# A change to a kernel

A Trainium2 kernel in raw Bass. Each change is traced through the code before it is run; then its result is given, and at the end why.

## The inputs

From the reference program:

~~~python
D_MODEL = 1024
BATCH = 1
SEQ = 1024
DEPTH = 1
DEC_BATCH = 8
DEC_SEQ = 1
PAST_LEN = 8192
PAGE_SIZE = 128
GDN_HEAD_DIM = 128
GDN_WIDTH = D_MODEL // 2
GDN_HEADS = GDN_WIDTH // GDN_HEAD_DIM
GDN_CHUNK = 64
CONV_WIDTH = 4
S5_CH_PER_GROUP = 16
S5_WIDTH = D_MODEL - GDN_WIDTH
S5_GROUPS = S5_WIDTH // S5_CH_PER_GROUP
S5_STATE = 64
MIX_WIDTH = GDN_WIDTH + S5_WIDTH
QKV_WIDTH = 3 * GDN_WIDTH
IN_COLS = QKV_WIDTH + GDN_WIDTH + 2 * GDN_HEADS + S5_WIDTH
N_EXPERTS = 16
N_EXPERT_GROUPS = 4
EXPERTS_PER_GROUP = N_EXPERTS // N_EXPERT_GROUPS
TOP_K = 2
D_EXPERT = 256
NORM_EPS = 1e-6
kernel_name = 'hymba_gdn_s5_grouped_moe_step'
~~~

The reference program's inputs, by name, type and shape:

~~~text
x_prompt: float32 [1, 1024, 1024]
x_sample: float32 [8, 1, 1024]
c_prompt: float32 [1, 1024]
c_sample: float32 [8, 1024]
state_conv: float32 [1, 8, 3, 1536]
state_gdn: float32 [1, 8, 4, 128, 128]
state_s5_re: float32 [1, 8, 32, 64]
state_s5_im: float32 [1, 8, 32, 64]
norm1_g: float32 [1, 1024]
norm2_g: float32 [1, 1024]
w_ada: float32 [1, 1024, 6144]
b_ada: float32 [1, 6144]
w_in: float32 [1, 1024, 2568]
conv_w: float32 [1, 4, 1536]
a_log: float32 [1, 4]
dt_bias: float32 [1, 4]
gdn_norm_g: float32 [1, 128]
s5_lambda_re: float32 [1, 32, 64]
s5_lambda_im: float32 [1, 32, 64]
s5_log_dt: float32 [1, 32]
s5_b_re: float32 [1, 32, 64, 16]
s5_b_im: float32 [1, 32, 64, 16]
s5_c_re: float32 [1, 32, 16, 64]
s5_c_im: float32 [1, 32, 16, 64]
s5_d: float32 [1, 512]
s5_glu_w: float32 [1, 512, 512]
s5_glu_b: float32 [1, 512]
s5_norm_g: float32 [1, 512]
w_out: float32 [1, 1024, 1024]
w_router: float32 [1024, 16]
b_router: float32 [16]
w_gate: float32 [1, 16, 1024, 256]
w_up: float32 [1, 16, 1024, 256]
w_down: float32 [1, 16, 256, 1024]
final_g: float32 [1024]
~~~

## The kernel

This version passes the check below. Parts that the changes do not touch are left out, as marked.

~~~python
from contextlib import ExitStack
import concourse.bass as bass
from concourse import mybir
ALU = mybir.AluOpType
ACT = mybir.ActivationFunctionType
AX = mybir.AxisListType
F32 = mybir.dt.float32
I32 = mybir.dt.int32
U32 = mybir.dt.uint32
P = 128
D = 1024
KD = D // P
SEQ = 1024
NT = SEQ // P
DEC = 8
T = SEQ + DEC
HEADS = 4
GW = 512
# ... lines 19 to 22 left out
CH = 16
ST = 64
LAGS = 8
NCH = SEQ // LAGS
EXPERTS = 16
# ... lines 28 to 33 left out
        self.sem, self.at, self.n = sem, at, 0
    def did(self, ins, name=None):
        ins.then_inc(self.sem, 1)
        self.n += 1
        if name is not None:
            self.at[name] = self.n
    def wait(self, eng, name):
        eng.wait_ge(self.sem, self.at.get(name, 1))
    def drain(self, eng):
        if self.n:
            eng.wait_ge(self.sem, self.n)
def emit(nc, A, O, marks):
    ctx = ExitStack()
    def sem(name):
        return ctx.enter_context(nc.semaphore(name))
    def steps(name):
        return Steps(sem(name), marks.setdefault(name, {}))
    def dram(name, shape, dt=F32):
        return nc.dram_tensor(name, shape, dt, kind="Internal").ap()
    with ctx:
        sb = lambda name, shape, dt=F32: ctx.enter_context(nc.sbuf_tensor(name, shape, dt))
        ps = [ctx.enter_context(nc.psum_tensor(f"bank{i}", [P, 512], F32)) for i in range(8)]
# ... lines 56 to 63 left out
        def bc(ap, shape, axis=2):
            return ap.unsqueeze(axis).to_broadcast(shape)
# ... lines 66 to 81 left out
        fsb = lambda name, shape, dt=F32: front.enter_context(nc.sbuf_tensor(name, shape, dt))
        loads1, x_land = sem("loads1"), sem("x_land")
        ada_land = [sem(f"ada_land{q}") for q in range(4)]
        pe, act, dve, pool = steps("s1_pe"), steps("s1_act"), steps("s1_dve"), steps("s1_pool")
        ada_in = fsb("ada_in", [P, 4, KD, 512])
        X = fsb("X", [P, 9, D])
# ... lines 88 to 96 left out
        def load_rows(eng, some, at):
            for v, n in some:
                eng.dma_start(vrow[at:at + n, :], v.rearrange("(m p) -> m p", p=P)).then_inc(loads1, 16)
                at += n
        with nc.Block() as block:
# ... lines 102 to 113 left out
            def _(a):
# ... lines 115 to 117 left out
                a.dma_start(X[:, 0:NT, :], A["x_prompt"][0].rearrange("(i p) d -> p i d", p=P)).then_inc(x_land, 16)
                a.dma_start(X[0:DEC, NT, :], A["x_sample"].rearrange("b o d -> (b o) d")).then_inc(x_land, 16)
# ... lines 120 to 236 left out
        msb = lambda name, shape, dt=F32: mid.enter_context(nc.sbuf_tensor(name, shape, dt))
        V = msb("V", [P, GROUPS, LAGS, CH])
        Vd = msb("Vd", [DEC, GW])
        NG = 8
# ... lines 241 to 251 left out
        ROUND = 12582912.0
        mid2 = ctx.enter_context(ExitStack())
        msb = lambda name, shape, dt=F32: mid2.enter_context(nc.sbuf_tensor(name, shape, dt))
        Z = msb("Z", [P, 9, GW])
        gates = msb("gates", [P, 9, 8])
        Og = msb("Og", [P, 9, GW])
# ... lines 258 to 279 left out
        s5_land, s5_x0, s5_c = sem("s5_land"), sem("s5_x0"), sem("s5_c")
# ... lines 281 to 283 left out
        w_land, w_first = [sem("w_in_a"), sem("w_in_b")], sem("w_first")
        gate_land, conv_land, conv_out = sem("gate_land"), sem("conv_land"), sem("conv_out")
        pe, act, dve, pool = steps("s2_pe"), steps("s2_act"), steps("s2_dve"), steps("s2_pool")
        with nc.Block() as block:
            @block.sync
            def _(sp):
# ... lines 290 to 299 left out
                sp.dma_start(dtl[:, :], s5["log_dt"].unsqueeze(0).to_broadcast([P, GROUPS])).then_inc(s5_land, 16)
# ... lines 301 to 434 left out
            def _(g):
# ... lines 436 to 442 left out
                pool.did(g.affine_select(out=J[:, :], in_=J[:, :], compare_op=ALU.not_equal, fill=-1.0, base=-ST,
                                         pattern=[[-1, P]], channel_multiplier=1))
                pool.drain(g)
                pool.did(g.affine_select(out=J[:, :], in_=J[:, :], compare_op=ALU.not_equal, fill=1.0, base=ST,
                                         pattern=[[-1, P]], channel_multiplier=1), "clear")
                pool.did(g.memset(pick[:, :, :], 0.0))
                pool.drain(g)
                pool.did(g.affine_select(out=pick[:, :, :], in_=pick[:, :, :], compare_op=ALU.not_equal, fill=1.0,
                                         base=0, pattern=[[1, 8], [-1, 8]], channel_multiplier=0))
# ... lines 452 to 456 left out
                pool.did(g.affine_select(out=upper[:, :], in_=upper[:, :], compare_op=ALU.is_ge, fill=0.0,
                                         base=0, pattern=[[1, P]], channel_multiplier=-1))
                pool.did(g.affine_select(out=neg_lo[:, :], in_=neg_lo[:, :], compare_op=ALU.is_ge, fill=-BIG,
                                         base=0, pattern=[[1, P]], channel_multiplier=-1))
                pool.did(g.affine_select(out=big_up[:, :], in_=big_up[:, :], compare_op=ALU.is_ge, fill=0.0,
                                         base=0, pattern=[[1, P]], channel_multiplier=-1))
                for j, b in enumerate((16, 32, 64)):
                    blocks = bd[:, j, :].rearrange("p (n b) -> p n b", b=b)
                    pool.drain(g)
                    pool.did(g.affine_select(out=blocks, in_=blocks, compare_op=ALU.is_ge, fill=0.0,
                                             base=0, pattern=[[-b, P // b], [0, b]], channel_multiplier=1))
                    pool.drain(g)
                    pool.did(g.affine_select(out=blocks, in_=blocks, compare_op=ALU.is_ge, fill=0.0,
                                             base=b - 1, pattern=[[b, P // b], [0, b]], channel_multiplier=-1))
# ... lines 471 to 474 left out
            def _(v):
# ... lines 476 to 496 left out
                def tt(out, x, y, op, name=None, wait=True):
                    if wait:
                        dve.drain(v)
                    dve.did(v.tensor_tensor(out, x, y, op), name)
                def ts(out, x, c1, c2, op1, op2, name=None):
                    dve.drain(v)
                    dve.did(v.tensor_scalar(out, x, c1, c2, op1, op2) if c2 is not None else v.tensor_scalar(out, x, c1, None, op1), name)
# ... lines 504 to 576 left out
        s3 = ctx.enter_context(ExitStack())
# ... lines 578 to 595 left out
        Y, vb, kTn, at, qg, kd = (hT[:, :, :].rearrange("p k t -> p (k t)")[:, n * 1024:(n + 1) * 1024]
                                  .rearrange("p (b l h n) -> p b l h n", b=2, l=2, h=2) for n in range(6))
        egl = t3("egl", [P, 2, HEADS])
        r, u = t3("r", half), t3("u", half)
# ... lines 600 to 607 stand in the diff
            return qkvT[:, m, c * P:(c + 1) * P]
# ... lines 609 to 625 stand in the diff
                pool.did(g.memset(sp_t[:, 1, :, :], 0.0), "masks")
                for c in range(NT):
                    b = c % 2
                    for l in range(2):
# ... lines 630 to 636 left out
                        act.wait(g, f"D{c}_{l}")
# ... lines 638 to 649 left out
            def _(t):
# ... lines 651 to 664 left out
                def scan_step(c, l, step):
                    b = c % 2
                    bank = ps[6 + l]
                    for hh in range(2):
                        h = 2 * l + hh
                        lo, hi = bank[:, hh * P:(hh + 1) * P], bank[:, 256 + hh * P:256 + (hh + 1) * P]
# ... lines 671 to 691 left out
                for c in range(NT):
# ... lines 693 to 760 left out
                    for k in range(1, 4):
# ... lines 762 to 768 left out
                        for l in range(2):
                            act.wait(t, f"Z{k}_{c}_{l}")
                            if k == 1:
                                act.wait(t, f"X{c}_{l}")
# ... lines 773 to 784 left out
            def _(a):
# ... lines 786 to 812 left out
                for c in range(NT):
# ... lines 814 to 838 left out
                    for l in range(2):
                        pe.wait(a, f"X{c}_{l}")
# ... lines 841 to 847 left out
            def _(v):
# ... lines 849 to 874 left out
                def two(ap):
                    return ap.rearrange("p (h n) -> p h n", h=2)
                def scan_r(c):
                    if c >= 0:
                        for l in range(2):
                            pe.wait(v, f"ks{c}_{l}")
                            for hh in range(2):
                                h = 2 * l + hh
                                dve.did(v.scalar_tensor_tensor(out=r[:, l, hh, :], in0=ps[6 + l][:, hh * P:(hh + 1) * P], scalar=nbe[:, c, h:h + 1],
                                                               in1=vb[:, c % 2, l, hh, :], op0=ALU.mult, op1=ALU.add), f"r{c}_{l}")
                def scan_s(c):
                    if c == 4:
                        v.wait_ge(zland, 16 * (SLOTS // 2 + 2))
                    if c >= 0:
                        for l in range(2):
                            pe.wait(v, f"o{c}_{l}")
                            dve.did(v.tensor_tensor(two(Og[:, c, l * 256:(l + 1) * 256]), two(ps[6 + l][:, 256:512]),
                                                    bc(rn[:, c, 2 * l:2 * l + 2], [P, 2, P]), ALU.mult))
# ... lines 893 to 896 left out
                for c in range(NT):
# ... lines 898 to 911 left out
                    for l in range(2):
                        pe.wait(v, f"kk{c}_{l}")
                        act.wait(v, f"D{c}_{l}")
# ... lines 915 to 943 left out
        s_in_land = sem("gdn_state_in")
# ... lines 945 to 957 left out
        with nc.Block() as block:
# ... lines 959 to 967 left out
            def _(g):
# ... lines 969 to 971 left out
                pool.did(g.affine_select(out=d8, in_=d8, compare_op=ALU.is_equal, fill=0.0, base=0,
                                         pattern=[[1, DEC], [-1, DEC]], channel_multiplier=0))
# ... lines 974 to 1124 left out
        ada_col_land = [sem("ada_col_land0"), sem("ada_col_land1")]
# ... lines 1126 to 1131 left out
        tt_land, s5_out = sem("tt_land"), sem("s5_out")
        pe, act, dve, pool = steps("s4_pe"), steps("s4_act"), steps("s4_dve"), steps("s4_pool")
        with nc.Block() as block:
# ... lines 1135 to 1194 left out
            def _(t):
                pool.wait(t, "clear")
                for q in range(4):
# ... lines 1198 to 1210 left out
                    for x in range(NG):
                        for v_ in range(2):
                            sl = slice(LAGS - 1, 2 * LAGS - 1) if v_ == 0 else slice(0, LAGS)
# ... lines 1214 to 1233 left out
                    lo, hi = q * NG, (q + 1) * NG
# ... lines 1235 to 1276 left out
            def _(a):
                for q in range(4):
# ... lines 1279 to 1301 left out
                    for bnk in range(2):
                        c0 = (q * NG + 4 * bnk) * CH
# ... lines 1304 to 1312 left out
            def _(v):
                def tt(out, x, y, op, name=None, wait=True):
                    if wait:
                        dve.drain(v)
                    dve.did(v.tensor_tensor(out, x, y, op), name)
                tt(X0r[:, :, :], X0[:, :, :], bc(LC[:, 0, :, 1], [P, GROUPS, DEC]), ALU.mult)
                tt(X0i[:, :, :], X0[:, :, :], bc(LC[:, 1, :, 1], [P, GROUPS, DEC]), ALU.mult, "x0")
                def tables(q):
                    gs = slice(q * NG, (q + 1) * NG)
                    CL, CS, Ec, Es = CL2[:, q % 2], CS2[:, q % 2], Ec2[:, q % 2], Es2[:, q % 2]
                    def table(dst, tmp, lam, x, y, n, op, name, first=0):
                        shape = [P, NG, n, CH]
# ... lines 1325 to 1354 left out
                for q in range(4):
# ... lines 1356 to 1386 left out
                    dve.did(v.tensor_tensor(modT[:, m0:m0 + 8, :], ps[7][:, 256:328].rearrange("p (m n) -> p m n", m=8),
                                            bc(vecT[:, B_ADA + m0:B_ADA + m0 + 8], [P, 8, 9]), ALU.add), f"mod{q}")
        s4a.close()
# ... lines 1390 to 1396 stand in the diff
        b_r = sb("b_r", [P, EXPERTS])
        land6, rland = sem("land6"), sem("rland")
        s5s = ctx.enter_context(ExitStack())
        t5 = lambda name, shape: s5s.enter_context(nc.sbuf_tensor(name, shape, F32))
# ... lines 1401 to 1403 left out
        g_land = sem("glu_land")
        pe, act, dve = steps("s5_pe"), steps("s5_act"), steps("s5_dve")
        with nc.Block() as block:
            @block.sync
            def _(sp):
                sp.dma_start(glu_w[:, :, :], A["s5_glu_w"][0].rearrange("(k p) n -> p k n", p=P)).then_inc(g_land, 16)
                sp.dma_start(glu_b[:, :], A["s5_glu_b"][0:1, :].to_broadcast([P, GW])).then_inc(g_land, 16)
# ... lines 1411 to 1414 left out
                sp.dma_start(b_r[:, :], A["b_router"].unsqueeze(0).to_broadcast([P, EXPERTS])).then_inc(rland, 16)
# ... lines 1416 to 1489 left out
        t6 = lambda name, shape, dt=F32: s6.enter_context(nc.sbuf_tensor(name, shape, dt))
        H2 = t6("H2", [P, 9, D])
        rowsP = V[:, :, :, :].rearrange("p g k c -> p (g k c)")[:, 0:3 * D].rearrange("p (n d) -> p n d", n=3)
        rowsD = Yt[0:DEC, :, :].rearrange("p i n -> p (i n)")[:, 0:3 * D].rearrange("p (n d) -> p n d", n=3)
        r6 = room(small_room[:, :])
        A2 = r6(P, KD, 9)
        h2T = V[:, :, :, :].rearrange("p g k c -> p (g k c)")[:, 3 * D:4 * D].rearrange("p (k n) -> p k n", k=KD)
        EE = [P, 9, EXPERTS]
# ... lines 1498 to 1502 left out
        gu_in, dn_in = ([sem(f"{n}_even"), sem(f"{n}_odd")] for n in ("gate_up_land", "down_land"))
        def load_gate_up(sp, e, b):
            for dst, src in ((wgu[:, b, :, 0:FE], wg_v), (wgu[:, b, :, FE:2 * FE], wu_v)):
# ... lines 1506 to 1523 stand in the diff
        with nc.Block() as block:
            @block.sync
            def _(sp):
                pe.wait(sp, "mix8_1")
# ... lines 1528 to 1554 stand in the diff
                dve.wait(t, f"H2_{i}")
                if i >= 1:
                    act.wait(t, f"h2T{i - 1}")
                for k in range(KD):
                    mm = t.transpose(ps[4 + k // 4][:, (k % 4) * P:(k % 4) * P + n], H2[0:n, i, k * P:(k + 1) * P], ident[0:n, 0:n])
                pe.did(mm, f"h2T{i}")
            def route(t, i):
# ... lines 1562 to 1571 stand in the diff
                for n, base in enumerate((GT1, None, SH2)):
                    for half_ in range(2):
                        b = 2 * n + half_
                        for k in range(4 * half_, 4 * half_ + 4):
                            src = A2[:, k, :] if base is None else modT[:, base + k, :]
# ... lines 1577 to 1586 left out
                for i in range(9):
                    n = P if i < NT else DEC
                    for half_ in range(2):
# ... lines 1590 to 1592 left out
                        for k in range(KD):
                            mm = t.matmul(ps[b][0:n, :], hT[:, k, i * P:i * P + n], w_out[:, k, half_ * 512:(half_ + 1) * 512], start=(k == 0), stop=(k == KD - 1))
# ... lines 1595 to 1608 stand in the diff
                    n, half_ = b // 2, b % 2
                    pe.wait(a, f"row{b}")
                    act.did(a.activation(rowsP[:, n, half_ * 512:(half_ + 1) * 512], ps[b % 4][:, :], ACT.Copy))
                    act.did(a.activation(rowsD[:, n, half_ * 512:(half_ + 1) * 512], ps[4 + b % 4][0:DEC, :], ACT.Copy), f"row{b}")
# ... lines 1613 to 1635 stand in the diff
                    dve.drain(v)
                    dve.did(v.tensor_tensor(out, x, y, op), name)
                dve.did(v.tensor_scalar(A2[:, :, :], modT[:, SC2:SC2 + 8, :], 1.0, None, ALU.add))
                tt(A2[:, :, :], A2[:, :, :], bc(vecT[:, N2G:N2G + 8], [P, 8, 9]), ALU.mult, "A2")
# ... lines 1640 to 1656 stand in the diff
                    act.wait(v, f"ss{i}")
                    dve.did(v.tensor_scalar(small[0:n, 10 + i:11 + i], small[0:n, i:i + 1], 1.0 / D, EPS, ALU.mult, ALU.add), f"ms{i}")
                    act.wait(v, f"rms{i}")
                    dve.did(v.reciprocal(small[0:n, 20 + i:21 + i], small[0:n, 10 + i:11 + i]))
                    dve.drain(v)
# ... lines 1662 to 1740 stand in the diff
                    dve.did(v.tensor_reduce(col[:, 2 + n, :], tmp[:, :, :], AX.X, ALU.add))
                tt(col[:, 4, :], col[:, 2, :], col[:, 3, :], ALU.add)
                dve.drain(v)
# ... lines 1744 to 1794 stand in the diff
            body(0)
            with eng.Fori(1, PAIRS) as it:
                with eng.If(it < used):
                    body(it)
            if tail is not None:
                tail(*(eng.value_load(exp_t[0:1, EXPERTS + n:EXPERTS + n + 1], min_val=n * EXPERTS // 2 - 1, max_val=n * PAIRS - 1) for n in (1, 2)))
        with nc.Block() as block:
            @block.sync
            def _(sp):
                with sp.Fori(1, EXPERTS // 2) as it:
                    for b in range(2):
                        done = sp.value_load(exp_t[0:1, bass.ds(it * 2 + (b - 1), 1)], min_val=1, max_val=SLOTS)
                        sp.wait_ge(gu_ps, done)
                        load_gate_up(sp, it * 2 + b, b)
                        sp.wait_ge(dn_ps, done)
# ... lines 1810 to 1825 stand in the diff
            def _(t):
                def buffer(s):
                    return (t.value_load(slot_t[0:1, bass.ds(s, 1), 0], min_val=0, max_val=1),
                            *(t.value_load(slot_t[0:1, bass.ds(s, 1), n], min_val=0, max_val=16 * EXPERTS // 2) for n in (1, 2)))
                def transposes(it, p, s):
                    t.wait_ge(x_in[p], (it + 1) * 16)
# ... lines 1832 to 1879 left out
            def _(a):
                def out(it, p, s):
                    a.wait_ge(dn_ps, s + 1)
                    if not (isinstance(it, int) and it == 0):
                        a.wait_ge(y_out[p], it * 16)
                    a.activation(yo[p][:, 0:512], ps[5][:, :], ACT.Copy).then_inc(y_half, 1)
                    a.activation(yo[p][:, 512:D], ps[6][:, :], ACT.Copy).then_inc(y_sb, 1)
                    a.wait_ge(y_half, s + 1)
                    a.wait_ge(y_sb, s + 1)
                    a.dma_start(ys_v[bass.ds(s, 1)].rearrange("o p d -> (o p) d"), yo[p][:, :]).then_inc(y_out[p], 16)
                def body(it):
                    for p in range(2):
                        s = it * 2 + p
                        static = isinstance(it, int)
# ... lines 1894 to 1899 left out
                def tail(it, s):
                    out(it, 1, s)
                    for p in range(2):
                        a.wait_ge(y_out[p], it * 16 + 16)
# ... lines 1904 to 1940 left out
        fland, ygot, y_fin = sem("fland"), [sem(f"ygot{n}") for n in range(3)], [sem(f"y_fin{n}") for n in range(2)]
        pe, act, dve = steps("s8_pe"), steps("s8_act"), steps("s8_dve")
        with nc.Block() as block:
            @block.sync
            def _(sp):
                sp.dma_start(fg[:, :], A["final_g"].unsqueeze(0).to_broadcast([P, D])).then_inc(fland, 16)
# ... lines 1947 to 1955 left out
            def _(g):
                for i in range(9):
# ... lines 1958 to 1961 left out
                    for j in range(2):
                        g.indirect_dma_start(ya[0:n, i % 3, j, :], None, ys_d, bass.IndirectOffsetOnAxis(ap=pos[0:n, i, j:j + 1], axis=0)).then_inc(ygot[i % 3], 16)
# ... lines 1964 to 2042 left out
    for _ in range(2):
# ... lines 2044 to 2057 left out
~~~

## The check

Each version is built for the chip and then run in the instruction-level simulator with its race detector on. The run must end, and the outputs must be finite and agree with the reference within bounds. A version can fail by a data race, a semaphore race, a deadlock, NaN or inf, wrong values, a read of memory that it has not written, or a refusal by the build. The simulator fills memory that was never written with NaN and refuses most reads of bytes that still belong to an earlier tile.

## Change 1, to the kernel above

~~~diff
--- before.py
+++ after.py
@@ -600,8 +600,12 @@
         S = t3("S", [P, HEADS, P])
         zland = sem("zland")
         SLOTS = 2 * T // P + EXPERTS
-        xs_d = dram("xs_d", ((SLOTS + 4) * P, D))
-        ys_d = xs_d
+        REGION = -(-T // P)
+        BLOCKS = EXPERTS * REGION + 4
+        h2_d = dram("h2_d", (T, D))
+        ids_d = dram("ids_d", (BLOCKS * P, 1), I32)
+        ys_d = dram("ys_d", ((SLOTS + 4) * P, D))
+        ids_zero, ids_clear = s3.enter_context(nc.sbuf_tensor("ids_zero", [P, BLOCKS], I32)), sem("ids_clear")
         hp_land, s_out = sem("hp_land"), sem("gdn_out")
         pe, act, dve, pool = steps("s3_pe"), steps("s3_act"), steps("s3_dve"), steps("s3_pool")
         def chunk(m, c):
@@ -609,17 +613,21 @@
         with nc.Block() as block:
             @block.sync
             def _(sp):
+                pool.wait(sp, "no_ids")
+                sp.dma_start(ids_d.rearrange("(p b) o -> p (b o)", p=P), ids_zero[:, :]).then_inc(ids_clear, 16)
                 sp.dma_start(hp[:, 0, :], A["dt_bias"][0:1, :].to_broadcast([P, HEADS])).then_inc(hp_land, 16)
                 sp.dma_start(hp[:, 1, :], A["a_log"][0:1, :].to_broadcast([P, HEADS])).then_inc(hp_land, 16)
                 pool.wait(sp, "zeros")
                 for n in range(SLOTS // 2 + 2):
-                    sp.dma_start(xs_d[n * 2 * P:(n + 1) * 2 * P, :].rearrange("(a p) d -> p a d", p=P),
+                    sp.dma_start(ys_d[n * 2 * P:(n + 1) * 2 * P, :].rearrange("(a p) d -> p a d", p=P),
                                  Og[:, 4:8, :].rearrange("p i n -> p (i n)").rearrange("p (a d) -> p a d", a=2)).then_inc(zland, 16)
+                sp.wait_ge(ids_clear, 16)
                 dve.wait(sp, "S7_1")
                 sp.dma_start(O["gdn_p"][0, 0].rearrange("h k v -> k h v"), S[:, :, :]).then_inc(s_out, 16)
                 sp.wait_ge(s_out, 16)
             @block.gpsimd
             def _(g):
+                pool.did(g.memset(ids_zero[:, :], 0), "no_ids")
                 pool.did(g.memset(Og[:, 4:9, :], 0.0), "zeros")
                 pool.did(g.memset(S[:, :, :], 0.0))
                 pool.drain(g)
@@ -1390,7 +1398,7 @@
         X2 = sb("X2", [P, 9, D])
         combine = sb("combine", [P, 9, 2])
         pos = sb("pos", [P, 9, 2], U32)
-        slot_t = sb("slot_t", [1, SLOTS, 3], I32)
+        slot_t = sb("slot_t", [1, SLOTS + 2, 4], I32)
         exp_t = sb("exp_t", [1, EXPERTS + 3], I32)
         w_out = sb("w_out", [P, KD, D])
         w_r = sb("w_r", [P, KD, EXPERTS])
@@ -1506,18 +1514,25 @@
                 sp.dma_start(dst, src[bass.ds(e, 1)].rearrange("o p k f -> (o p) k f")).then_inc(gu_in[b], 16)
         def load_down(sp, e, b):
             sp.dma_start(wdn[:, b], wd_v[bass.ds(e, 1)].rearrange("o p k d -> (o p) k d")).then_inc(dn_in[b], 16)
-        lg = r6(*EE)
-        sel, m1, oh1, oh2, tmp = (r6(*EE) for _ in range(5))
-        g4 = r6(P, 6, 36)
+        ids, spot = r6(P, 9).bitcast(I32), r6(P, 9, 2).bitcast(U32)
+        h2_out = sem("h2_out")
+        lg, sel, oh1, oh2 = (r6(*EE) for _ in range(4))
+        cnt, before = r6(*EE), r6(P, 10, EXPERTS)
+        mk, tmp = r6(*EE), r6(*EE)
+        ebase = r6(P, EXPERTS)
+        pair = r6(P, 36, 3)
+        pmax = r6(P, 36, 2)
+        gsum, gtop = r6(P, 9, 4), r6(P, 9, 4)
         col = r6(P, 8, 9)
         rank_e = r6(P, 16)
-        sidx = r6(P, SLOTS, EXPERTS)
-        cmp_ = r6(P, SLOTS, EXPERTS)
-        cnt = r6(*EE)
-        ex = r6(P, 4, EXPERTS)
+        S2_ = SLOTS + 2
+        sidx = r6(P, S2_, EXPERTS)
+        cmp_ = r6(P, S2_, EXPERTS)
+        ex = r6(P, 5, EXPERTS)
         valid = r6(P, 1)
         upx = r6(P, P)
         ones_m = r6(P, P)
+        ROUTED = ((0, 1, 2), (3, 4, 5), (6,), (7, 8))
         scat = sem("scat")
         pe, act, dve, pool = steps("s6_pe"), steps("s6_act"), steps("s6_dve"), steps("s6_pool")
         GT1, SH2, SC2, GT2 = 16, 24, 32, 40
@@ -1528,27 +1543,37 @@
                 for e in range(2):
                     load_gate_up(sp, e, e)
                     load_down(sp, e, e)
+                for i in range(9):
+                    n = P if i < NT else DEC
+                    dve.wait(sp, f"H2_{i}")
+                    sp.dma_start(h2_d[i * P:i * P + n, :], H2[0:n, i, :]).then_inc(h2_out, 16)
+                sp.wait_ge(h2_out, 16 * 9)
             @block.gpsimd
             def _(g):
                 pool.did(g.memset(upx[:, :], 1.0))
                 pool.did(g.memset(ones_m[:, :], 1.0))
-                pool.did(g.memset(lg[:, :, :], 0.0))
+                pool.did(g.memset(lg[:, :, :], 0.5))
                 pool.did(g.memset(valid[:, :], 0.0))
+                pool.did(g.memset(before[:, 0, :], 0.0))
                 pool.drain(g)
                 pool.did(g.memset(valid[0:DEC, :], 1.0))
                 for e in range(16):
                     pool.did(g.memset(rank_e[:, e:e + 1], float(16 - e)))
-                pool.did(g.iota(sidx[:, :, :], pattern=[[1, SLOTS], [0, EXPERTS]], base=0, channel_multiplier=0,
+                pool.did(g.iota(sidx[:, :, :], pattern=[[1, S2_], [0, EXPERTS]], base=0, channel_multiplier=0,
+                                allow_small_or_imprecise_dtypes=True))
+                pool.did(g.iota(ids, pattern=[[P, 9]], base=0, channel_multiplier=1))
+                pool.did(g.iota(ebase[:, :], pattern=[[REGION * P, EXPERTS]], base=0, channel_multiplier=0,
                                 allow_small_or_imprecise_dtypes=True))
                 pool.drain(g)
                 pool.did(g.affine_select(out=upx[:, :], in_=upx[:, :], compare_op=ALU.is_gt, fill=0.0, base=0,
                                          pattern=[[1, P]], channel_multiplier=-1), "consts")
-                dve.wait(g, "pos")
-                g.wait_ge(zland, 16 * (SLOTS // 2 + 2))
-                for i in range(9):
-                    n = P if i < NT else DEC
-                    for j in range(2):
-                        g.indirect_dma_start(xs_d, bass.IndirectOffsetOnAxis(ap=pos[0:n, i, j:j + 1], axis=0), H2[0:n, i, :], None).then_inc(scat, 16)
+                g.wait_ge(ids_clear, 16)
+                for r, tiles in enumerate(ROUTED):
+                    dve.wait(g, f"pos{r}")
+                    for i in tiles:
+                        n = P if i < NT else DEC
+                        for j in range(2):
+                            g.indirect_dma_start(ids_d, bass.IndirectOffsetOnAxis(ap=spot[0:n, i, j:j + 1], axis=0), ids[0:n, i:i + 1], None).then_inc(scat, 16)
                 g.wait_ge(scat, 16 * 18)
             def route_T(t, i):
                 n = P if i < NT else DEC
@@ -1562,10 +1587,17 @@
                 n = P if i < NT else DEC
                 act.wait(t, f"h2T{i}")
                 if i >= 1:
-                    dve.wait(t, f"lg{i - 1}")
+                    act.wait(t, f"lg{i - 1}")
                 for k in range(KD):
                     mm = t.matmul(ps[6][0:n, 0:EXPERTS], h2T[:, k, 0:n], w_r[:, k, :], start=(k == 0), stop=(k == KD - 1))
                 pe.did(mm, f"lg{i}")
+            def ranks(t, r):
+                lo, hi = ROUTED[r][0], ROUTED[r][-1] + 1
+                dve.wait(t, f"cnt{r}")
+                if r > 0:
+                    dve.wait(t, f"pos{r - 1}")
+                t.matmul(ps[7][:, 0:(hi - lo) * EXPERTS], upx[:, :], cnt[:, lo:hi, :].rearrange("p i e -> p (i e)"), start=True, stop=False)
+                pe.did(t.matmul(ps[7][:, 0:(hi - lo) * EXPERTS], ones_m[:, :], before[:, lo:hi, :].rearrange("p i e -> p (i e)"), start=False, stop=True), f"ranks{r}")
             @block.tensor
             def _(t):
                 dve.wait(t, "A2")
@@ -1595,14 +1627,17 @@
                         pe.did(mm, f"mix{i}_{half_}")
                         if half_ == 0 and i >= 2:
                             route(t, i - 2)
+                            if i in (5, 8):
+                                ranks(t, (i - 5) // 3)
                     if i >= 1:
                         route_T(t, i - 1)
                 route(t, 7)
+                ranks(t, 2)
                 route_T(t, 8)
                 route(t, 8)
-                dve.wait(t, "oh")
-                t.matmul(ps[4][:, 0:144], upx[:, :], cnt[:, :, :].rearrange("p i e -> p (i e)"), start=True, stop=True)
-                pe.did(t.matmul(ps[5][:, 0:144], ones_m[:, :], cnt[:, :, :].rearrange("p i e -> p (i e)"), start=True, stop=True), "cnt")
+                ranks(t, 3)
+                dve.wait(t, "pos3")
+                pe.did(t.matmul(ps[5][:, 0:EXPERTS], ones_m[:, :], before[:, 9, :], start=True, stop=True), "total")
             @block.scalar
             def _(a):
                 for b in range(6):
@@ -1613,23 +1648,26 @@
                 def route_copy(i):
                     n = P if i < NT else DEC
                     pe.wait(a, f"h2T{i}")
-                    if i >= 1:
-                        pe.wait(a, f"lg{i - 1}")
                     for half_ in range(2):
                         act.did(a.activation(h2T[:, 4 * half_:4 * half_ + 4, 0:n],
                                              ps[4 + half_][:, :].rearrange("p (k n) -> p k n", k=4)[:, :, 0:n], ACT.Copy), f"h2T{i}")
+                def scores(i):
+                    n = P if i < NT else DEC
+                    pe.wait(a, f"lg{i}")
+                    act.did(a.activation(lg[0:n, i, :], ps[6][0:n, 0:EXPERTS], ACT.Sigmoid), f"lg{i}")
+                pool.wait(a, "consts")
                 for i in range(9):
                     n = P if i < NT else DEC
                     if i >= 2:
                         route_copy(i - 2)
+                        scores(i - 2)
                     dve.wait(a, f"x1_{i}")
                     act.did(a.activation(H2[0:n, i, :], X2[0:n, i, :], ACT.Square, accum_out=small[0:n, i:i + 1]), f"ss{i}")
                     dve.wait(a, f"ms{i}")
                     act.did(a.activation(small[0:n, 10 + i:11 + i], small[0:n, 10 + i:11 + i], ACT.Sqrt), f"rms{i}")
-                route_copy(7)
-                route_copy(8)
-                dve.wait(a, "lg8")
-                act.did(a.activation(lg[:, :, :], lg[:, :, :], ACT.Sigmoid), "scores")
+                for i in (7, 8):
+                    route_copy(i)
+                    scores(i)
             @block.vector
             def _(v):
                 def tt(out, x, y, op, name=None):
@@ -1640,17 +1678,73 @@
                 act.wait(v, "row5")
                 v.wait_ge(land6, 48)
                 pool.wait(v, "consts")
-                def copy_lg(i):
-                    n = P if i < NT else DEC
-                    pe.wait(v, f"lg{i}")
-                    dve.did(v.tensor_copy(lg[0:n, i, :], ps[6][0:n, 0:EXPERTS]), f"lg{i}")
+                dve.did(v.memset(ex[:, 3, :], 1.0))
+                def choose(r):
+                    lo, hi = ROUTED[r][0], ROUTED[r][-1] + 1
+                    n, g = hi - lo, 4 * (hi - lo)
+                    act.wait(v, f"lg{hi - 1}")
+                    shape, one, two = [P, n, EXPERTS], oh1[:, lo:hi, :], oh2[:, lo:hi, :]
+                    sl, m_ = sel[:, lo:hi, :], mk[:, lo:hi, :]
+                    pr, pm = pair[:, 0:g, :], pmax[:, 0:g, :]
+                    gs_, gt_ = gsum[:, 0:n, :], gtop[:, 0:n, :]
+                    dve.did(v.tensor_tensor(sl, lg[:, lo:hi, :], bc(b_r[:, :], shape, 1), ALU.add))
+                    x4 = sl.rearrange("p i (g a b) -> p (i g) a b", a=2, b=2)
+                    dve.drain(v)
+                    dve.did(v.tensor_tensor(pm, x4[:, :, :, 0], x4[:, :, :, 1], ALU.max))
+                    dve.did(v.tensor_tensor(pr[:, :, 0:2], x4[:, :, :, 0], x4[:, :, :, 1], ALU.add))
+                    tt(pr[:, :, 2], pm[:, :, 0], pm[:, :, 1], ALU.add)
+                    dve.drain(v)
+                    dve.did(v.tensor_reduce(gs_.rearrange("p i g -> p (i g)"), pr, AX.X, ALU.max))
+                    dve.drain(v)
+                    c0, c1 = col[:, 0, 0:n], col[:, 1, 0:n]
+                    dve.did(v.tensor_reduce(c0, gs_, AX.X, ALU.max))
+                    tt(gt_, gs_, bc(c0, [P, n, 4]), ALU.is_equal)
+                    tt(gt_, gt_, bc(rank_e[:, 12:16], [P, n, 4], 1), ALU.mult)
+                    dve.drain(v)
+                    dve.did(v.tensor_reduce(c0, gt_, AX.X, ALU.max))
+                    tt(gt_, gt_, bc(c0, [P, n, 4]), ALU.is_equal)
+                    dve.drain(v)
+                    dve.did(v.tensor_scalar(gt_, gt_, 1e30, -1e30, ALU.mult, ALU.add))
+                    tt(sl.rearrange("p i (g r) -> p (i g) r", r=4), sl.rearrange("p i (g r) -> p (i g) r", r=4),
+                       gt_.rearrange("p i g -> p (i g)").unsqueeze(2).to_broadcast([P, g, 4]), ALU.add)
+                    for oh in (one, two):
+                        dve.drain(v)
+                        dve.did(v.tensor_reduce(c1, sl, AX.X, ALU.max))
+                        tt(m_, sl, bc(c1, shape), ALU.is_equal)
+                        tt(m_, m_, bc(rank_e[:, :], shape, 1), ALU.mult)
+                        dve.drain(v)
+                        dve.did(v.tensor_reduce(c1, m_, AX.X, ALU.max))
+                        tt(oh, m_, bc(c1, shape), ALU.is_equal)
+                        if oh is one:
+                            dve.drain(v)
+                            dve.did(v.scalar_tensor_tensor(out=sl, in0=oh, scalar=-2e30, in1=sl, op0=ALU.mult, op1=ALU.add))
+                    tt(cnt[:, lo:hi, :], one, two, ALU.add)
+                    if hi == 9:
+                        dve.drain(v)
+                        dve.did(v.tensor_scalar(cnt[:, NT, :], cnt[:, NT, :], valid[:, :], None, ALU.mult))
+                    for i in range(lo, hi):
+                        tt(before[:, i + 1, :], before[:, i, :], cnt[:, i, :], ALU.add, f"cnt{r}")
+                def place(r):
+                    lo, hi = ROUTED[r][0], ROUTED[r][-1] + 1
+                    n = hi - lo
+                    shape, m_, t_ = [P, n, EXPERTS], mk[:, lo:hi, :], tmp[:, lo:hi, :]
+                    pe.wait(v, f"ranks{r}")
+                    dve.did(v.tensor_tensor(t_, ps[7][:, 0:n * EXPERTS].rearrange("p (i e) -> p i e", e=EXPERTS), bc(ebase[:, :], shape, 1), ALU.add))
+                    for j, oh in enumerate((oh1, oh2)):
+                        tt(m_, oh[:, lo:hi, :], t_, ALU.mult)
+                        dve.drain(v)
+                        dve.did(v.tensor_reduce(col[:, 5 + j, lo:hi], m_, AX.X, ALU.add))
+                    dve.drain(v)
+                    dve.did(v.tensor_copy(spot[:, lo:hi, :], col[:, 5:7, lo:hi].rearrange("p n i -> p i n")), f"pos{r}")
                 for i in range(9):
                     n = P if i < NT else DEC
                     row = rowsP if i < NT else rowsD
                     for half_ in range(2):
                         b, c0 = 2 * (i % 2) + half_, half_ * 512
-                        if half_ == 1 and i >= 2:
-                            copy_lg(i - 2)
+                        if half_ == 1 and i in (4, 7, 8):
+                            choose((4, 7, 8).index(i))
+                        if half_ == 1 and i in (5, 8):
+                            place((i - 5) // 3)
                         pe.wait(v, f"mix{i}_{half_}")
                         dve.did(v.tensor_tensor(H2[0:n, i, c0:c0 + 512], ps[b][0:n, :], row[0:n, 0, c0:c0 + 512], ALU.mult), f"mix{i}_{half_}")
                     tt(X2[0:n, i, :], X2[0:n, i, :], H2[0:n, i, :], ALU.add, f"x1_{i}")
@@ -1662,79 +1756,71 @@
                     dve.did(v.scalar_tensor_tensor(out=H2[0:n, i, :], in0=X2[0:n, i, :], scalar=small[0:n, 20 + i:21 + i], in1=row[0:n, 1, :],
                                                    op0=ALU.mult, op1=ALU.mult))
                     tt(H2[0:n, i, :], H2[0:n, i, :], row[0:n, 2, :], ALU.add, f"H2_{i}")
-                for i in (7, 8):
-                    copy_lg(i)
-                act.wait(v, "scores")
+                place(2)
+                choose(3)
+                place(3)
                 b4 = lambda c: c.unsqueeze(2).to_broadcast(EE)
-                tt(sel[:, :, :], lg[:, :, :], bc(b_r[:, :], EE, 1), ALU.add)
-                q4 = sel[:, :, :].rearrange("p i (g r) -> p (i g) r", r=4)
-                for n, (x, y) in enumerate(((0, 1), (0, 2), (0, 3), (1, 2), (1, 3), (2, 3))):
-                    tt(g4[:, n, :], q4[:, :, x], q4[:, :, y], ALU.add)
-                for n in range(1, 6):
-                    tt(g4[:, 0, :], g4[:, 0, :], g4[:, n, :], ALU.max)
-                gs_ = g4[:, 0, :].rearrange("p (i g) -> p i g", g=4)
-                g4s = [P, 9, 4]
-                dve.drain(v)
-                dve.did(v.tensor_reduce(col[:, 0, :], gs_, AX.X, ALU.max))
-                v1, v2 = (g4[:, n, :].rearrange("p (i g) -> p i g", g=4) for n in (1, 2))
-                tt(v1, gs_, bc(col[:, 0, :], g4s), ALU.is_equal)
-                tt(v1, v1, bc(rank_e[:, 12:16], g4s, 1), ALU.mult)
-                dve.drain(v)
-                dve.did(v.tensor_reduce(col[:, 0, :], v1, AX.X, ALU.max))
-                tt(v2, v1, bc(col[:, 0, :], g4s), ALU.is_equal)
-                ing = v2.rearrange("p i g -> p (i g)").unsqueeze(2).to_broadcast([P, 36, 4])
-                t4_ = tmp[:, :, :].rearrange("p i (g r) -> p (i g) r", r=4)
-                s4_ = sel[:, :, :].rearrange("p i (g r) -> p (i g) r", r=4)
-                tt(s4_, q4, ing, ALU.mult)
-                dve.drain(v)
-                dve.did(v.tensor_scalar(v1, v2, 1e30, -1e30, ALU.mult, ALU.add))
-                tt(s4_, s4_, v1.rearrange("p i g -> p (i g)").unsqueeze(2).to_broadcast([P, 36, 4]), ALU.add)
-                def first_max(oh):
-                    dve.drain(v)
-                    dve.did(v.tensor_reduce(col[:, 1, :], sel[:, :, :], AX.X, ALU.max))
-                    tt(m1[:, :, :], sel[:, :, :], b4(col[:, 1, :]), ALU.is_equal)
-                    tt(m1[:, :, :], m1[:, :, :], bc(rank_e[:, :], EE, 1), ALU.mult)
-                    dve.drain(v)
-                    dve.did(v.tensor_reduce(col[:, 1, :], m1[:, :, :], AX.X, ALU.max))
-                    tt(oh[:, :, :], m1[:, :, :], b4(col[:, 1, :]), ALU.is_equal)
-                first_max(oh1)
-                dve.drain(v)
-                dve.did(v.scalar_tensor_tensor(out=sel[:, :, :].rearrange("p i e -> p (i e)"), in0=oh1[:, :, :].rearrange("p i e -> p (i e)"), scalar=-2e30,
-                                               in1=sel[:, :, :].rearrange("p i e -> p (i e)"), op0=ALU.mult, op1=ALU.add))
-                first_max(oh2)
-                tt(cnt[:, :, :], oh1[:, :, :], oh2[:, :, :], ALU.add)
-                dve.drain(v)
-                dve.did(v.tensor_scalar(cnt[:, NT, :], cnt[:, NT, :], valid[:, :], None, ALU.mult), "oh")
-                pe.wait(v, "cnt")
-                tot = m1
-                dve.did(v.tensor_copy(tot[:, :, :].rearrange("p i e -> p (i e)"), ps[5][:, 0:144]))
-                dve.did(v.tensor_copy(sel[:, :, :].rearrange("p i e -> p (i e)"), ps[4][:, 0:144]))
-                dve.drain(v)
-                dve.did(v.tensor_copy(ex[:, 0, :], tot[:, 0, :]))
-                for i in range(1, 9):
-                    tt(sel[:, i, :], sel[:, i, :], ex[:, 0, :], ALU.add)
-                    tt(ex[:, 0, :], ex[:, 0, :], tot[:, i, :], ALU.add)
+                pe.wait(v, "total")
+                dve.did(v.tensor_copy(ex[:, 0, :], ps[5][:, 0:EXPERTS]))
                 dve.drain(v)
                 dve.did(v.tensor_scalar(ex[:, 0, :], ex[:, 0, :], 1.0 / P, 127.0 / P - 127.0 / 256, ALU.mult, ALU.add))
                 dve.drain(v)
                 dve.did(v.tensor_scalar(ex[:, 0, :], ex[:, 0, :], ROUND, -ROUND, ALU.add, ALU.add))
                 dve.drain(v)
                 dve.did(v.tensor_scalar(ex[:, 0, :], ex[:, 0, :], 1.0, None, ALU.max))
-                dve.did(v.memset(ex[:, 3, :], 1.0))
                 dve.drain(v)
                 dve.did(v.tensor_tensor_scan(ex[:, 1, :], ex[:, 3, :], ex[:, 0, :], 0.0, ALU.mult, ALU.add))
                 tt(ex[:, 2, :], ex[:, 1, :], ex[:, 0, :], ALU.subtract)
                 dve.drain(v)
                 dve.did(v.tensor_copy(exp_t[:, 0:EXPERTS], ex[0:1, 2, :]))
                 dve.drain(v)
-                dve.did(v.tensor_scalar(ex[:, 2, :], ex[:, 2, :], float(P), None, ALU.mult))
-                tt(sel[:, :, :], sel[:, :, :], bc(ex[:, 2, :], EE, 1), ALU.add)
+                dve.did(v.tensor_scalar(ex[:, 4, :], ex[:, 0, :], -1.0, float(REGION), ALU.mult, ALU.add))
+                dve.did(v.scalar_tensor_tensor(out=ex[:, 2, :], in0=ex[:, 2, :], scalar=float(P), in1=ebase[:, :], op0=ALU.mult, op1=ALU.subtract))
+                tt(cmp_[:, :, :], bc(ex[:, 1, :], [P, S2_, EXPERTS], 1), sidx[:, :, :], ALU.is_le)
+                dve.drain(v)
+                dve.did(v.tensor_reduce(sidx[:, :, 2], cmp_[:, :, :], AX.X, ALU.add))
+                tt(cmp_[:, :, :], cmp_[:, :, :], bc(ex[:, 4, :], [P, S2_, EXPERTS], 1), ALU.mult)
+                dve.drain(v)
+                dve.did(v.tensor_reduce(sidx[:, :, 1], cmp_[:, :, :], AX.X, ALU.add))
+                tt(sidx[0:1, :, 1:2], sidx[0:1, :, 1:2], sidx[0:1, :, 0:1], ALU.add)
+                dve.drain(v)
+                dve.did(v.tensor_scalar(slot_t[:, :, 3:4], sidx[0:1, :, 1:2], float(BLOCKS - 1), None, ALU.min))
+                dve.did(v.tensor_copy(sidx[:, :, 0], sidx[:, :, 2]))
+                dve.drain(v)
+                dve.did(v.tensor_scalar(sidx[:, :, 0], sidx[:, :, 0], float(EXPERTS - 1), None, ALU.min))
+                dve.drain(v)
+                e_, half_e, par = (x[0:1, :, 0:1] for x in (sidx, cmp_, sidx[:, :, 1:2]))
+                def ts(out, x, c1, c2):
+                    dve.drain(v)
+                    dve.did(v.tensor_scalar(out, x, c1, c2, ALU.mult, ALU.add))
+                ts(half_e, e_, 0.5, -0.25)
+                dve.drain(v)
+                dve.did(v.tensor_scalar(half_e, half_e, ROUND, -ROUND, ALU.add, ALU.add))
+                dve.drain(v)
+                dve.did(v.scalar_tensor_tensor(out=par, in0=half_e, scalar=-2.0, in1=e_, op0=ALU.mult, op1=ALU.add))
+                tt(e_, half_e, par, ALU.add)
+                dve.drain(v)
+                dve.did(v.tensor_copy(slot_t[:, :, 0:1], par))
+                ts(slot_t[:, :, 1:2], half_e, 16.0, 16.0)
+                dve.drain(v)
+                dve.did(v.tensor_scalar(e_, e_, 1.0, 16.0, ALU.max, ALU.mult))
+                dve.drain(v)
+                dve.did(v.tensor_copy(slot_t[:, :, 2:3], e_))
+                ts(ex[0:1, 3, 0:1], ex[0:1, 1, EXPERTS - 1:EXPERTS], 0.5, 0.25)
+                dve.drain(v)
+                dve.did(v.tensor_scalar(ex[0:1, 3, 0:1], ex[0:1, 3, 0:1], ROUND, -ROUND, ALU.add, ALU.add))
+                dve.drain(v)
+                dve.did(v.tensor_copy(exp_t[:, EXPERTS:EXPERTS + 1], ex[0:1, 3, 0:1]))
+                ts(exp_t[:, EXPERTS + 1:EXPERTS + 2], ex[0:1, 3, 0:1], 1.0, -1.0)
+                ts(exp_t[:, EXPERTS + 2:EXPERTS + 3], ex[0:1, 3, 0:1], 2.0, -1.0)
+                dve.at["slots"] = dve.n
+                tt(sel[:, :, :], tmp[:, :, :], bc(ex[:, 2, :], EE, 1), ALU.add)
                 for n, oh in enumerate((oh1, oh2)):
-                    tt(tmp[:, :, :], oh[:, :, :], sel[:, :, :], ALU.mult)
+                    tt(mk[:, :, :], oh[:, :, :], sel[:, :, :], ALU.mult)
                     dve.drain(v)
-                    dve.did(v.tensor_reduce(col[:, 5 + n, :], tmp[:, :, :], AX.X, ALU.add))
-                dve.drain(v)
-                dve.did(v.tensor_copy(pos[:, :, :], col[:, 5:7, :].rearrange("p n i -> p i n")), "pos")
+                    dve.did(v.tensor_reduce(col[:, 5 + n, :], mk[:, :, :], AX.X, ALU.add))
+                dve.drain(v)
+                dve.did(v.tensor_copy(pos[:, :, :], col[:, 5:7, :].rearrange("p n i -> p i n")))
                 for n, oh in enumerate((oh1, oh2)):
                     tt(tmp[:, :, :], oh[:, :, :], lg[:, :, :], ALU.mult)
                     dve.drain(v)
@@ -1744,51 +1830,23 @@
                 dve.did(v.reciprocal(col[:, 4, :], col[:, 4, :]))
                 for n in range(2):
                     tt(combine[:, :, n], col[:, 2 + n, :], col[:, 4, :], ALU.mult)
-                tt(cmp_[:, :, :], bc(ex[:, 1, :], [P, SLOTS, EXPERTS], 1), sidx[:, :, :], ALU.is_le)
-                dve.drain(v)
-                dve.did(v.tensor_reduce(sidx[:, :, 0], cmp_[:, :, :], AX.X, ALU.add))
-                dve.drain(v)
-                dve.did(v.tensor_scalar(sidx[:, :, 0], sidx[:, :, 0], float(EXPERTS - 1), None, ALU.min))
-                dve.drain(v)
-                e_, half_e, par = (x[0:1, :, 0:1] for x in (sidx, cmp_, sidx[:, :, 1:2]))
-                def ts(out, x, c1, c2):
-                    dve.drain(v)
-                    dve.did(v.tensor_scalar(out, x, c1, c2, ALU.mult, ALU.add))
-                ts(half_e, e_, 0.5, -0.25)
-                dve.drain(v)
-                dve.did(v.tensor_scalar(half_e, half_e, ROUND, -ROUND, ALU.add, ALU.add))
-                dve.drain(v)
-                dve.did(v.scalar_tensor_tensor(out=par, in0=half_e, scalar=-2.0, in1=e_, op0=ALU.mult, op1=ALU.add))
-                tt(e_, half_e, par, ALU.add)
-                dve.drain(v)
-                dve.did(v.tensor_copy(slot_t[:, :, 0:1], par))
-                ts(slot_t[:, :, 1:2], half_e, 16.0, 16.0)
-                dve.drain(v)
-                dve.did(v.tensor_scalar(e_, e_, 1.0, 16.0, ALU.max, ALU.mult))
-                dve.drain(v)
-                dve.did(v.tensor_copy(slot_t[:, :, 2:3], e_))
-                ts(ex[0:1, 3, 0:1], ex[0:1, 1, EXPERTS - 1:EXPERTS], 0.5, 0.25)
-                dve.drain(v)
-                dve.did(v.tensor_scalar(ex[0:1, 3, 0:1], ex[0:1, 3, 0:1], ROUND, -ROUND, ALU.add, ALU.add))
-                dve.drain(v)
-                dve.did(v.tensor_copy(exp_t[:, EXPERTS:EXPERTS + 1], ex[0:1, 3, 0:1]))
-                ts(exp_t[:, EXPERTS + 1:EXPERTS + 2], ex[0:1, 3, 0:1], 1.0, -1.0)
-                ts(exp_t[:, EXPERTS + 2:EXPERTS + 3], ex[0:1, 3, 0:1], 2.0, -1.0)
-                dve.at["slots"] = dve.n
         s6.close()
         s7 = ctx.enter_context(ExitStack())
-        t7 = lambda name, shape: s7.enter_context(nc.sbuf_tensor(name, shape, F32))
+        t7 = lambda name, shape, dt=F32: s7.enter_context(nc.sbuf_tensor(name, shape, dt))
         xin = [t7(f"xin{p}", [P, D]) for p in range(2)]
         xT = [t7(f"xT{p}", [P, KD, P]) for p in range(2)]
         sg = [t7(f"sg{p}", [P, FE]) for p in range(2)]
         hh_ = [t7(f"hh{p}", [P, FE]) for p in range(2)]
         aT = [t7(f"aT{p}", [P, 2, P]) for p in range(2)]
         yo = [t7(f"yo{p}", [P, D]) for p in range(2)]
+        who = [t7(f"who{p}", [P, 1], I32) for p in range(2)]
+        who_in = [sem(f"who_in{p}") for p in range(2)]
+        listed = sem("listed")
         x_in, y_out = ([sem(f"{n}{p}") for p in range(2)] for n in ("x_in", "y_out"))
         y_half, xT_half = sem("y_half"), sem("xT_half")
         xT_ps, xT_sb, gu_ps, silu_sb, h_sb, aT_ps, aT_sb, dn_ps, y_sb = (sem(n) for n in (
             "xT_ps", "xT_sb", "gu_ps", "silu_sb", "h_sb", "aT_ps", "aT_sb", "dn_ps", "y_sb"))
-        xs_v = ys_v = xs_d.rearrange("(s p) d -> s p d", p=P)
+        ids_v, ys_v = (x.rearrange("(s p) d -> s p d", p=P) for x in (ids_d, ys_d))
         PAIRS = SLOTS // 2
         def pairs(eng, body, tail=None):
             used = eng.value_load(exp_t[0:1, EXPERTS:EXPERTS + 1], min_val=EXPERTS // 2, max_val=PAIRS)
@@ -1810,16 +1868,27 @@
                         load_down(sp, it * 2 + b, b)
             @block.gpsimd
             def _(g):
-                def load(s, p):
-                    g.dma_start(xin[p][:, :], xs_v[bass.ds(s, 1)].rearrange("o p d -> p (o d)")).then_inc(x_in[p], 16)
+                def list_in(s, p):
+                    at = g.value_load(slot_t[0:1, bass.ds(s, 1), 3], min_val=0, max_val=BLOCKS - 1)
+                    g.dma_start(who[p][:, :], ids_v[bass.ds(at, 1)].rearrange("o p d -> p (o d)")).then_inc(who_in[p], 16)
+                def load(it, p):
+                    g.wait_ge(who_in[p], it * 16 + 16)
+                    g.sem_inc(listed, 1)
+                    g.wait_ge(scat, 16 * 18)
+                    g.indirect_dma_start(xin[p][:, :], None, h2_d, bass.IndirectOffsetOnAxis(ap=who[p][:, 0:1], axis=0)).then_inc(x_in[p], 16)
                 def body(it):
                     if isinstance(it, int):
-                        load(1, 1)
+                        load(0, 1)
                     else:
                         g.wait_ge(xT_ps, it * 2)
-                        load(it * 2 + 1, 1)
+                        load(it, 1)
                     g.wait_ge(xT_ps, it * 2 + 1)
-                    load(it * 2 + 2, 0)
+                    list_in(it * 2 + 2, 0)
+                    load(it + 1, 0)
+                    g.wait_ge(x_in[1], it * 16 + 16)
+                    list_in(it * 2 + 3, 1)
+                list_in(0, 0)
+                list_in(1, 1)
                 load(0, 0)
                 pairs(g, body)
             @block.tensor
~~~

### Trace

1. The diff, hunk by hunk.
 - Stage 3: `xs_d` goes. `h2_d` (1032 x 1024), `ids_d` (BLOCKS*P, 1) int32 and a separate `ys_d` arrive, with `ids_zero` and `ids_clear`. SP clears `ids_d`.
 - `slot_t` becomes [1, 34, 4].
 - Stage 6 room: new `ids`, `spot`, `before`, `mk`, `ebase`, `pair`, `pmax`, `gsum`, `gtop`, wider `sidx`/`cmp_`/`ex`; `g4` and `m1` go. New `h2_out`.
 - SP stores H2 to `h2_d`; Pool scatters token ids to `ids_d` by group.
 - PE: `ranks` into `ps[7]`, a total into `ps[5]`. ACT: `scores` takes the sigmoid straight from `ps[6]`.
 - DVE: `choose`/`place` per group replace one late routing pass; the slot table moves ahead of `pos`.
 - Stage 7: `who`, `who_in`, `listed`; Pool loads a list block, then gathers rows.

2. Sizes and clear. SLOTS = 2064//128 + 16 = 32, REGION = 9, BLOCKS = 148, `ids_d` has 18944 rows. `(p b) o -> p (b o)` gives [128,148], matching `ids_zero`. The memset is named "no_ids" and SP waits for it; SP waits `ids_clear` 16 before the block ends, so `s3` may release `ids_zero`. Pool waits `ids_clear` again before scattering. The `ys_d` clear covers 18*256 = 4608 = 36*128 rows. The removed Pool `zland` wait guarded `xs_d`; DVE's `v.wait_ge(zland, ...)` at c == 4 still consumes the full 288.

3. Does the stage 6 room hold it? In words per partition the old sum from A2 is 2729 and the new one 3048. The size of `small_room` is in left-out lines, so growth of 1276 bytes cannot be tested.

4. Can PE, ACT and DVE deadlock? DVE at i=4, half 1, runs `choose(0)`, which waits ACT lg2. PE issues `route(2)` after mix4_0; that needs ACT h2T2, which needs route_T(2) at the end of PE's i=3 and so H2_2. ACT runs `route_copy(2)` and `scores(2)` before it waits x1_4. No edge comes back from DVE i=4 half 1. At i=5, `ranks(0)` needs cnt0, already made, and `place(0)` follows. At i=7, `choose(1)` needs lg5, from route(5) in i=7 half 0. At i=8, PE does route(6) and ranks(1) before mix8_1; ranks(1) needs cnt1 from DVE i=7. DVE then does choose(2) and place(1). After the loop PE does route(7), ranks(2), route_T(8), route(8), ranks(3), while DVE does place(2), choose(3), place(3). "total" waits pos3. The order is acyclic.

5. PSUM. `ps[7]` was read by ACT for row3; DVE waits row5 before producing cnt0, and ranks(0) waits cnt0. Each later ranks waits `pos{r-1}`, after DVE's read. `ps[6]`: PE waits ACT `lg{i-1}`. `ps[5]` for the total follows route(8), which waited ACT h2T8, the last reader. One accumulation pair per bank at a time, the first with `start=True`, as the Trainium skill's PSUM page asks; at most 48 columns. mix stays on banks 0 to 3.

6. The `pe.wait(a, lg{i-1})` in `route_copy` is gone. Does ACT overwrite h2T while PE reads it? `scores(i-1)` waits pe `lg{i-1}` and precedes `route_copy(i)` on ACT, including 7 and 8. Closed.

7. Values of routing. Best two of four is max(a+b, c+d, max(a,b)+max(c,d)), which `pair` forms. The mask leaves chosen scores plus 0 and others near -1e30; the first pick then loses 2e30. Lanes 8 and up of tile 8 hold 0.5 from the memset, ordered by "consts" on ACT and DVE, and `valid` zeroes their counts. `before[:, i+1]` is a running sum; `upx` and `ones_m` products add to the exclusive rank. Rank plus 1152e stays at or below 18311, exact in fp32 and inside 18944.

8. DVE hazards. The Trainium skill's Vector page says a same-engine read-after-write is not safe by itself, and names a semaphore among the cures. In `choose`, pm and the first two pair columns are independent; `tt` drains before the third. Reductions are preceded by drains, and the `before` adds drain. `place` starts with a PE wait, then `tt` drains. `ex[:,3]` is set long before the scan. Nothing unordered is found.

9. Slot table. cmp_ is 1 for experts ended by slot s; its sum is E. The weighted sum is 9E - start, plus s from column 0, still intact, giving block 9E + (s-start). Past the total: 144 + s - total, clamped at 147; this reads cleared zeros, thus token 0. Column 0 is replaced only after column 3 is formed. `ex2` = 128*start - 1152e, and `sel = tmp + ex2` gives the `ys_d` row. `tmp` still holds all nine tiles, as four places filled 0:3, 3:6, 6, 7:9. `slots` now marks an earlier DVE count; no printed waiter uses it, and stage 7 stands in a new Block.

10. Ids. `ids` = 128i + p, drained before use; 9*2 scatters make 18, and Pool waits 16*18. Targets are unique per valid token and expert. `h2_d` gets 8*128 + 8 rows, and SP waits 144 before the block ends.

11. Stage 7 by hand. Before: list_in(0,0), list_in(1,1), load(0,0) waits who_in[0] 16. Body 0: load(0,1) waits who_in[1] 16; xT_ps >= 1 shows PE passed x_in[0], so gather 0 has finished reading who[0]; list_in(2,0), load(1,0) waits 32; x_in[1] >= 16 frees who[1]; list_in(3,1). Body 7: load(7,1) waits xT_ps 14 and who_in[1] 128; list_in(16,0), load(8,0) waits 144. Last possible trip 15: slots 32 and 33, inside 34. No two of these Pool DMAs share one semaphore in flight. `listed` has no waiter, so no wait on it can be raced; `sem_inc` is not described by the Trainium skill, so its legality is unsettled.

12. Is anything left in flight? After the last trip, load(it+1,0) into xin[0] and list_in(it*2+3,1) into who[1] have no printed final wait. The xin[0] stray existed before. The who[1] stray is new, a little past byte 30720 of the stage 7 region, if `s7` is laid out in order. Whether `s7` closes and stage 8 writes there is in left-out lines (1904 to 1940). This stays a possible data race, not a shown one.

13. Weighing. Routing, banks, indices and semaphore counts close. The open risks are the trailing `who[1]` load, the room size and `sem_inc`, in that order. The riskiest new access that does close is the reuse of `who[p]`, held by `g.wait_ge(xT_ps, it * 2 + 1)` and `g.wait_ge(x_in[1], it * 16 + 16)`. The forecast is a pass, with a data race as the main alternative.

Verdict before the run: it passes the check (chance of passing: 68 in 100).

### Result

The version passed the check. It also gave the right result on a Trainium2 chip.

## Why change 1 passed

A near version produced NaN or inf:

~~~text
NonfiniteError: xs_d has 27648 nan elements, 21.09375%
~~~

From that version to this one (the hunks that bear on the fault; 9 others are left out):

~~~diff
--- before.py
+++ after.py
@@ -599,9 +599,12 @@
         r, u = t3("r", half), t3("u", half)
         S = t3("S", [P, HEADS, P])
+        zland = sem("zland")
         SLOTS = 2 * T // P + EXPERTS
         REGION = -(-T // P)
         BLOCKS = EXPERTS * REGION + 4
-        xs_d = dram("xs_d", (BLOCKS * P, D))
-        ys_d = xs_d
+        h2_d = dram("h2_d", (T, D))
+        ids_d = dram("ids_d", (BLOCKS * P, 1), I32)
+        ys_d = dram("ys_d", ((SLOTS + 4) * P, D))
+        ids_zero, ids_clear = s3.enter_context(nc.sbuf_tensor("ids_zero", [P, BLOCKS], I32)), sem("ids_clear")
         hp_land, s_out = sem("hp_land"), sem("gdn_out")
         pe, act, dve, pool = steps("s3_pe"), steps("s3_act"), steps("s3_dve"), steps("s3_pool")
@@ -611,6 +614,13 @@
             @block.sync
             def _(sp):
+                pool.wait(sp, "no_ids")
+                sp.dma_start(ids_d.rearrange("(p b) o -> p (b o)", p=P), ids_zero[:, :]).then_inc(ids_clear, 16)
                 sp.dma_start(hp[:, 0, :], A["dt_bias"][0:1, :].to_broadcast([P, HEADS])).then_inc(hp_land, 16)
                 sp.dma_start(hp[:, 1, :], A["a_log"][0:1, :].to_broadcast([P, HEADS])).then_inc(hp_land, 16)
+                pool.wait(sp, "zeros")
+                for n in range(SLOTS // 2 + 2):
+                    sp.dma_start(ys_d[n * 2 * P:(n + 1) * 2 * P, :].rearrange("(a p) d -> p a d", p=P),
+                                 Og[:, 4:8, :].rearrange("p i n -> p (i n)").rearrange("p (a d) -> p a d", a=2)).then_inc(zland, 16)
+                sp.wait_ge(ids_clear, 16)
                 dve.wait(sp, "S7_1")
                 sp.dma_start(O["gdn_p"][0, 0].rearrange("h k v -> k h v"), S[:, :, :]).then_inc(s_out, 16)
@@ -618,5 +628,6 @@
             @block.gpsimd
             def _(g):
-                pool.did(g.memset(Og[:, NT, :], 0.0))
+                pool.did(g.memset(ids_zero[:, :], 0), "no_ids")
+                pool.did(g.memset(Og[:, 4:9, :], 0.0), "zeros")
                 pool.did(g.memset(S[:, :, :], 0.0))
                 pool.drain(g)
@@ -1529,4 +1544,9 @@
                     load_gate_up(sp, e, e)
                     load_down(sp, e, e)
+                for i in range(9):
+                    n = P if i < NT else DEC
+                    dve.wait(sp, f"H2_{i}")
+                    sp.dma_start(h2_d[i * P:i * P + n, :], H2[0:n, i, :]).then_inc(h2_out, 16)
+                sp.wait_ge(h2_out, 16 * 9)
             @block.gpsimd
             def _(g):
@@ -1547,4 +1568,5 @@
                 pool.did(g.affine_select(out=upx[:, :], in_=upx[:, :], compare_op=ALU.is_gt, fill=0.0, base=0,
                                          pattern=[[1, P]], channel_multiplier=-1), "consts")
+                g.wait_ge(ids_clear, 16)
                 for r, tiles in enumerate(ROUTED):
                     dve.wait(g, f"pos{r}")
@@ -1552,5 +1574,5 @@
                         n = P if i < NT else DEC
                         for j in range(2):
-                            g.indirect_dma_start(xs_d, bass.IndirectOffsetOnAxis(ap=pos[0:n, i, j:j + 1], axis=0), H2[0:n, i, :], None).then_inc(scat, 16)
+                            g.indirect_dma_start(ids_d, bass.IndirectOffsetOnAxis(ap=spot[0:n, i, j:j + 1], axis=0), ids[0:n, i:i + 1], None).then_inc(scat, 16)
                 g.wait_ge(scat, 16 * 18)
             def route_T(t, i):
@@ -1836,15 +1869,25 @@
             @block.gpsimd
             def _(g):
-                def load(s, p):
+                def list_in(s, p):
                     at = g.value_load(slot_t[0:1, bass.ds(s, 1), 3], min_val=0, max_val=BLOCKS - 1)
-                    g.dma_start(xin[p][:, :], xs_v[bass.ds(at, 1)].rearrange("o p d -> p (o d)")).then_inc(x_in[p], 16)
+                    g.dma_start(who[p][:, :], ids_v[bass.ds(at, 1)].rearrange("o p d -> p (o d)")).then_inc(who_in[p], 16)
+                def load(it, p):
+                    g.wait_ge(who_in[p], it * 16 + 16)
+                    g.sem_inc(listed, 1)
+                    g.wait_ge(scat, 16 * 18)
+                    g.indirect_dma_start(xin[p][:, :], None, h2_d, bass.IndirectOffsetOnAxis(ap=who[p][:, 0:1], axis=0)).then_inc(x_in[p], 16)
                 def body(it):
                     if isinstance(it, int):
-                        load(1, 1)
+                        load(0, 1)
                     else:
                         g.wait_ge(xT_ps, it * 2)
-                        load(it * 2 + 1, 1)
+                        load(it, 1)
                     g.wait_ge(xT_ps, it * 2 + 1)
-                    load(it * 2 + 2, 0)
+                    list_in(it * 2 + 2, 0)
+                    load(it + 1, 0)
+                    g.wait_ge(x_in[1], it * 16 + 16)
+                    list_in(it * 2 + 3, 1)
+                list_in(0, 0)
+                list_in(1, 1)
                 load(0, 0)
                 pairs(g, body)
~~~

The riskiest place is the partly filled expert block. Stage 7 reads lists of 128 entries, while the scatter writes an entry only for a routed token. `sp.dma_start(ids_d.rearrange("(p b) o -> p (b o)", p=P), ids_zero[:, :])` fills the rest with 0, and `g.wait_ge(ids_clear, 16)` puts that fill before the scatters. A padding entry then names token 0, whose row SP stored in `h2_d` and waited for with `sp.wait_ge(h2_out, 16 * 9)`. The gather therefore reads written, finite rows.

The near version scattered H2 rows straight into `xs_d`, with no clear at all, and read whole blocks with `g.dma_start(xin[p][:, :], xs_v[bass.ds(at, 1)]...)`. Its message gives 27648 elements as 21.09375%, so the access covers 131072 elements, which is 128 x 1024: one block. 27648 / 1024 is 27 rows, so 101 rows were written and 27 were padding. The message does not name the instruction; this block load is the likely one. The deciding rule is in the statement of the check: memory never written holds NaN. The message shows it at work.

The kernel before the change was protected by its `zland` clear of `xs_d`, on which Pool waited before its scatter.

The trace in hindsight. Steps 2, 9 and 10 together decided it: the list is cleared and waited for, a zero entry means token 0, and `h2_d` is fully stored. Step 9 applied the zeros only to slots "Past the total"; the padding inside a partly filled block, which the near version's 27 rows show, was not named. The recounts agree: 2729 and 3048 words, 18944 rows, 18311, and waits of 128 and 144 in body 7.

The pass settles the room size of step 3 and the legality of `sem_inc` in step 11. It shows no race reported for the trailing `who[1]` load of step 12 in this run. Steps 3 and 12 rested on left-out lines, as did the PE side of the `xT_ps` argument in step 11.

To carry over. When a change replaces a cleared, padded row buffer by a list of indices, check that every list entry read in a partly filled block is initialised before the scatter, and that the default index names a row that has been written.
